# A change to a kernel

A Trainium2 kernel in Tile. Each change is traced through the code before it is run; then its result is given, and at the end why.

## The inputs

From the reference program:

~~~python
D_MODEL = 1024
BATCH = 1
SEQ = 512
DEPTH = 2
GRID_W = 64
CTX_LEN = 256
N_MIXERS = 2
FF_HIDDEN = 2816
RW_HEAD = 64
RW_HEADS = D_MODEL // RW_HEAD
DECAY_LORA = 64
AAA_LORA = 64
GATE_LORA = 160
HY_N_FILT = 2
HY_BANDS = 16
HY_EMB = 2 * HY_BANDS + 1
HY_HID = 64
HY_FAST_DECAY = 0.3
HY_SLOW_DECAY = 1.5
HY_TARGET = 1e-2
NORM_EPS = 1e-6
GN_EPS = 64e-5
N_RWKV = (DEPTH + N_MIXERS - 1) // N_MIXERS
N_HYENA = DEPTH // N_MIXERS
kernel_name = 'hybrid_rwkv7_hyena_diffusion_block'
F32 = jnp.float32
_first_inputs = setup_inputs
~~~

The reference program's inputs, by name, type and shape:

~~~text
x: float32 [1, 512, 1024]
c: float32 [1, 1024]
ctx: float32 [1, 256, 1024]
c_ctx: float32 [1024]
mod_w: float32 [2, 1024, 9216]
mod_b: float32 [2, 9216]
norm_g: float32 [2, 3, 1024]
ffn_w_gu: float32 [2, 2, 1024, 5632]
ffn_w_down: float32 [2, 2, 2816, 1024]
rw_mix: float32 [1, 6, 1024]
rw_w_rkv: float32 [1, 3, 1024, 1024]
rw_w_o: float32 [1, 1024, 1024]
rw_w0: float32 [1, 2, 1024]
rw_w1: float32 [1, 2, 1024, 64]
rw_w2: float32 [1, 2, 64, 1024]
rw_a0: float32 [1, 2, 1024]
rw_a1: float32 [1, 2, 1024, 64]
rw_a2: float32 [1, 2, 64, 1024]
rw_g1: float32 [1, 1024, 160]
rw_g2: float32 [1, 160, 1024]
rw_k_k: float32 [1, 1024]
rw_k_a: float32 [1, 1024]
rw_r_k: float32 [1, 16, 64]
rw_ln_g: float32 [1, 1024]
rw_ln_b: float32 [1, 1024]
hy_w_in: float32 [1, 1024, 3072]
hy_conv_w: float32 [1, 3, 3072]
hy_conv_b: float32 [1, 3072]
hy_f_w1: float32 [1, 33, 64]
hy_f_b1: float32 [1, 64]
hy_f_freq: float32 [1, 2, 64]
hy_f_w2: float32 [1, 64, 64]
hy_f_b2: float32 [1, 64]
hy_f_w3: float32 [1, 64, 2048]
hy_deltas: float32 [1, 2, 1024]
hy_bias: float32 [1, 2, 1024]
hy_w_out: float32 [1, 1024, 1024]
final_g: float32 [1024]
~~~

## The kernel

This version passes the check below. Parts that the changes do not touch are left out, as marked.

~~~python
import math
from contextlib import ExitStack
import numpy as np
import concourse.bass as bass
import concourse.tile as tile
from concourse import mybir
F32 = mybir.dt.float32
F32R = mybir.dt.float32r
I32 = mybir.dt.int32
AF = mybir.ActivationFunctionType
ALU = mybir.AluOpType
AX = mybir.AxisListType
PSUM = bass.MemoryType.PSUM
DRAM = bass.MemoryType.DRAM
P = 128
D = 1024
DT = D // P
F = 2816
FT = F // P
TL = 512
TC = 256
# ... lines 22 to 30 stand in the diff
MXP = 2
MK = {ET.DVE, ET.Activation}
MKN = (2, 2, 2, 2, 0, 3, 3, 2)
MKO = 5
KW = 5
PQ = 3
# ... lines 37 to 49 stand in the diff
HALVES = [(0, TL // 2, "l"), (TL // 2, TL // 2, "l")]
_PV = (
    ["c", "cctx"]
    + [f"modb{i}{k}" for i in range(2) for k in range(9)]
    + [f"ng{i}{s}" for i in range(2) for s in range(3)]
    + ["fg"]
# ... lines 56 to 85 left out
def shape_constants():
    r = np.arange(P)
    parts = {}
    parts["ident"] = np.eye(P)
    parts["bo64"] = (r[:, None] // 64 == r[None] // 64) / 64.0
    sel = np.zeros((P, DT, 16))
    for m in range(DT):
        sel[r, m, 2 * m + r // 64] = 1.0
    parts["sel16"] = sel.reshape(P, P)
    s = r % 64
    t = np.arange(64)
    parts["tri"] = np.stack(
        [s[:, None] < t, s[:, None] <= t, s[:, None] > t, s[:, None] >= t], 1
    ).reshape(P, 2 * P)
    sc = np.ones((P, 6, 65))
    sc[:, :, 0] = 0.0
    parts["scan"] = sc.reshape(P, 390)
    parts["sgn"] = (1.0 - 2.0 * (r % 2)).reshape(P, 1)
    j = 2 * np.arange(16)[None, :, None] + (r // 64)[:, None, None]
    parts["id32"] = (np.arange(32)[None, None, :] == j).reshape(P, 512)
    o = 0
    for n, a in parts.items():
        CST[n] = (o, a.shape[1])
        o += a.shape[1]
    CST["all"] = (0, o)
    cst = np.concatenate([a.astype(np.float32) for a in parts.values()], axis=1)
    selT = np.zeros((48, DT, P), np.float32)
# ... lines 113 to 133 left out
def host_arrays(I):
    I = {k: np.asarray(v) for k, v in I.items()}
    A = {}
    A["xT"] = I["x"][0].T
    A["ctxT"] = I["ctx"][0].T
    v = pv_vectors(I)
    A["pv"] = np.concatenate([v[n].reshape(DT, P).T for n in _PV], axis=1)
    A["mod_w"] = I["mod_w"]
    A["wgu"] = I["ffn_w_gu"].reshape(4, D, 2 * F)
# ... lines 143 to 148 stand in the diff
    A["wa2"] = np.concatenate([wa2, wa2], axis=1)
    A["g1"] = I["rw_g1"][0]
    A["g2"] = I["rw_g2"][0]
    A["win"] = I["hy_w_in"][0]
    A["wout"] = I["hy_w_out"][0]
    A["fw1"] = I["hy_f_w1"][0]
    A["fw2"] = I["hy_f_w2"][0]
    A["fw3"] = I["hy_f_w3"][0]
    A["fsm"] = np.stack(
        [I["hy_f_b1"][0], I["hy_f_freq"][0, 0], I["hy_f_b2"][0], I["hy_f_freq"][0, 1]], axis=1
# ... lines 159 to 164 stand in the diff
        assert a.dtype == np.float32
    return A
class Norm:
    def __init__(self, K, X, i, s, segs):
        self.K, self.X, self.i, self.s, self.segs = K, X, i, s, segs
        self.acc, self.y, self.pb = ([None] * len(segs) for _ in range(3))
    def tile(self, tag, shape, h, bufs=1):
        return self.K.gnp.tile(shape, F32, tag=f"{tag}{h}", name=self.K.nm(tag), bufs=bufs)
    def sq(self, h, m):
        nc = self.K.nc
        o, w, _ = self.segs[h]
        src = self.X[m][:, o : o + w]
# ... lines 177 to 188 left out
        pt = self.K.sps(nt)
# ... lines 190 to 195 left out
    def bcast(self, h):
# ... lines 197 to 200 left out
        pt = self.K.sps(w)
# ... lines 202 to 205 left out
        self.pb[h] = self.tile("nacc", [P, w], h)[:, :w]
        nc.scalar.copy(self.pb[h], pt)
    def scaled(self, h, m, dst, gain):
        o, w, _ = self.segs[h]
# ... lines 210 to 213 left out
    def parts(self, pool, h, m, hi, lo):
        nc = self.K.nc
        o, w, _ = self.segs[h]
        gain, shift = self.mod(h)
        t = pool.tile([P, 512], F32, tag="nx", name=self.K.nm("nx"))[:, :w]
        self.scaled(h, m, t, gain)
        nc.scalar.activation(hi[:, o : o + w], t, AF.Identity, bias=shift[:, m : m + 1])
        nc.vector.scalar_tensor_tensor(
            lo[:, o : o + w], t, shift[:, m : m + 1], hi[:, o : o + w].bitcast(F32), ALU.add, ALU.subtract
        )
    def shifted(self, h, m, t):
        gain, shift = (v[:, m : m + 1] for v in self.mod(h))
        self.K.nc.scalar.activation(t, t, AF.Identity, scale=gain, bias=shift)
class K:
    def __init__(self, tc, A, ctx):
        self.tc, self.nc, self.A, self.ctx = tc, tc.nc, A, ctx
        self.cp = self.pool("const", 1)
        self.psp = None
        self.rawp = None
        self.splp = None
        self.dram = ctx.enter_context(tc.tile_pool(name="scratch", bufs=1, space=DRAM))
        self.bg = []
        self.uid = 0
    def pool(self, name, bufs, ctx=None):
        return (ctx or self.ctx).enter_context(self.tc.tile_pool(name=name, bufs=bufs))
    def psum(self, cx, bufs=8):
        self.psp = cx.enter_context(self.tc.tile_pool(name="psum", bufs=bufs, space=PSUM))
        self.sps = self.ps
    def raw_pool(self, cx, raw=2):
# ... lines 243 to 245 left out
    def split_pool(self, cx, bufs=3, raw=2):
        self.raw_pool(cx, raw)
        self.splp = self.pool("spl", bufs, cx)
    def nm(self, s):
        self.uid += 1
        return f"{s}_{self.uid}"
    def ps(self, w=512):
        return self.psp.tile([P, 512], F32, tag="ps", name=self.nm("ps"))[:, :w]
    def const(self, name, shape, dt=F32):
        return self.cp.tile(shape, dt, tag=name, name=name)
    def consts(self):
        nc, A = self.nc, self.A
        self.pvt = self.const("pv", [P, NPV])
# ... lines 259 to 266 left out
        self.cs = self.const("cs", [P, DT, 2])
        for j, n in enumerate(("c", "cctx")):
            nc.scalar.activation(self.cs[:, :, j], self.pv(n), AF.Silu)
    def c(self, n):
        o, w = CST[n]
        return self.cst[:, o : o + w]
    def pv(self, n):
        return self.pvt[:, PVI[n] : PVI[n] + DT]
# ... lines 275 to 292 left out
    def gate(self, who, i, s):
        return self.der_slot(who, i, s, 1)
# ... lines 295 to 300 left out
        raw = self.modp.tile([P, D], F32, tag="mraw", name=self.nm("mraw"), bufs=self.nmod)
# ... lines 302 to 314 left out
        row = self.modp.tile([2, D], F32, tag="mrow", name=self.nm("mrow"))
        for n in range(2):
            nc.scalar.copy(row[:, n * 512 : (n + 1) * 512], acc[n][:2, :])
        pt = self.ps(2 * DT)
# ... lines 319 to 349 left out
        for _ in range(n):
# ... lines 351 to 359 left out
    def plan(self, loads):
        self.wplan = list(loads)
        self.wq = []
        self.wfetch(self.nraw - 1)
    def wfetch(self, n):
        while self.wplan and len(self.wq) < n:
            src, k, cols, rows = self.wplan.pop(0)
            raw = self.rawp.tile([P, 2048], F32, tag="raw", name=self.nm("raw"))[:rows, : k * cols]
            raw = raw.rearrange("p (a c) -> p a c", a=k)
            self.nc.sync.dma_start(raw, src.rearrange("(a p) c -> p a c", p=rows))
            self.wq.append((raw, k, cols, rows))
    def wload(self):
        raw, n, cols, rows = self.wq.pop(0)
# ... lines 373 to 387 left out
        nc.tensor.matmul(out, wh, xh, start=start, stop=False)
        nc.tensor.matmul(out, wh, xl, start=False, stop=False)
        nc.tensor.matmul(out, wl, xh, start=False, stop=stop)
    def split(self, hi, lo, src, pool=False):
        self.nc.scalar.copy(hi, src)
        (self.nc.gpsimd if pool else self.nc.vector).tensor_tensor(lo, src, hi.bitcast(F32), ALU.subtract)
    def rsqrt(self, pool, v, shape, bufs=None, tags=("rsy", "rst")):
        nc = self.nc
        y = pool.tile(shape, F32, tag=tags[0], name=self.nm("rsy"), bufs=bufs)
        t = pool.tile(shape, F32, tag=tags[1], name=self.nm("rst"), bufs=bufs)
        self.rsqrt_into(y, t, v)
        return y
    def rsqrt_into(self, y, t, v):
        nc = self.nc
        nc.vector.tensor_scalar(y.bitcast(I32), v.bitcast(I32), 1, None, ALU.logical_shift_right)
        nc.vector.tensor_scalar(y.bitcast(I32), y.bitcast(I32), -1, 0x5F3759DF, ALU.mult, ALU.add)
        for _ in range(3):
# ... lines 405 to 411 stand in the diff
            wh, wl = W[m // 2]
            c = slice((m % 2) * P, (m % 2 + 1) * P)
            pt = self.ps(w)
            for k in range(n):
                self.mm3(pt, wh[k][:, c], wl[k][:, c], xh[k][:, o : o + w], xl[k][:, o : o + w], k == 0, k == n - 1)
            post(m, pt, o, w, h)
            nxt.sq(h, m)
        W[0] = self.wload()
# ... lines 420 to 432 stand in the diff
                nxt.stat(0)
            elif p == 1:
                nxt.bcast(0)
    def head(self, pool, tp, nrm, W):
        hh, hl = ([pool.tile([P, W], F32R, tag=f"{n}{m}", name=self.nm(n)) for m in range(DT)] for n in ("hh", "hl"))
        done = set()
        def parts(h):
            if h < len(nrm.segs) and h not in done:
                done.add(h)
                nrm.stat(h)
                nrm.bcast(h)
                for m in range(DT):
                    nrm.parts(tp, h, m, hh[m], hl[m])
        def prods(ws, seg, hs):
            o0, w0, _ = seg
            pts = [self.ps(w0) for _ in ws]
            for h in hs:
                parts(h)
                o, w, _ = nrm.segs[h]
# ... lines 452 to 463 left out
    def ffn(self, X, segs, i, s, f, parts, nrm, nxt, first=None):
        nc, tc = self.nc, self.tc
        W = sum(w for _, w, _ in segs)
        with ExitStack() as cx:
# ... lines 468 to 475 left out
            tp = self.pool("fft", 2, cx)
# ... lines 477 to 488 left out
            def post(m, pt, o, w, h):
                nc.vector.scalar_tensor_tensor(
                    X[m][:, o : o + w], pt, gates[nxt.segs[h][2]][:, m : m + 1], X[m][:, o : o + w], ALU.mult, ALU.add
                )
# ... lines 493 to 499 left out
            for n in parts:
                dh, dl = [], []
                for jp in range(j0, j0 + n, 2):
# ... lines 503 to 507 left out
                    cs = [slice(jj * P, (jj + 1) * P) for jj in range(2)]
# ... lines 509 to 531 left out
                for mp in range(0, DT, 2):
                    wh, wl = self.wload()
                    for m in (mp, mp + 1):
                        c = slice((m % 2) * P, (m % 2 + 1) * P)
                        for o, w, who in segs:
# ... lines 537 to 540 left out
                            nc.vector.scalar_tensor_tensor(
                                X[m][:, o : o + w], pt, gates[who][:, m : m + 1], X[m][:, o : o + w], ALU.mult, ALU.add
                            )
                    self.bg_step(2)
    def scratch(self, name, shape):
        return self.dram.tile(shape, F32, tag=name, name=name)
# ... lines 547 to 556 stand in the diff
        nm = lambda n, x: n + "".join(map(str, x))
        self.S_A = {x: self.scratch(nm("S_A", x), [6, P, NP, 2, 64]) for x in gd}
        self.S_K = {x: self.scratch(nm("S_K", x), [6, P, NP, 2, 64]) for x in gd}
    def head_rows(self, pool, tag, ri, n, nt, pad):
        nc = self.nc
        out = pool.tile([48, nt * P], F32R, tag=tag, name=self.nm(tag), bufs=1)
        pad = pad[:, : nt * 48].rearrange("p (a c) -> p a c", a=nt)
        nc.gpsimd.memset(pad, 0.0)
        for o in (0, 32):
            nc.scalar.copy(pad[:, :, o : o + n], ri)
        for j0 in range(0, nt, 4):
            k = min(4, nt - j0)
            pt = self.ps(k * P)
            for j in range(k):
                nc.tensor.transpose(pt[:48, j * P : (j + 1) * P], pad[:, j0 + j, :], self.ident)
            c = slice(j0 * P, (j0 + k) * P)
            nc.scalar.copy(out[:, c], pt[:48])
            nc.vector.tensor_sub(out[32:48, c], pt[32:48], out[32:48, c].bitcast(F32))
        return out
    def rwkv_proj(self, X, nrm, xclose):
        nc = self.nc
        A = self.A
        for m in range(DT):
            nc.sync.dma_start(self.S_x[m], X[m][:, :TL])
        with ExitStack() as cx:
            self.psq = cx.enter_context(self.tc.tile_pool(name="psq", bufs=PQ, space=PSUM))
# ... lines 583 to 586 left out
            raw = self.rawp.tile([P, 2048], F32, tag="raw", name=self.nm("raw"))[:48, :D]
# ... lines 588 to 637 left out
                    a = xp.tile([P, TA], F32R, tag="xh", name=self.nm("xh"))[:, :W]
                    b = xp.tile([P, TA], F32R, tag="xl", name=self.nm("xl"))[:, :W]
# ... lines 640 to 663 left out
            def first(wh, wl, ccs):
# ... lines 665 to 667 left out
                for q, (o, w, _) in enumerate(both):
# ... lines 669 to 674 left out
                    lo = lambda m: nc.vector.tensor_tensor(
# ... lines 676 to 802 left out
                a = xp.tile([P, TA], F32R, tag="xh", name=self.nm("gh"))[:rows, :TL]
                b = xp.tile([P, TA], F32R, tag="xl", name=self.nm("gl"))[:rows, :TL]
# ... lines 805 to 819 left out
    def rwkv_prep(self, bp):
        nc = self.nc
        cE = 0.5 * math.exp(-0.5)
        W = TA // 2
# ... lines 824 to 826 left out
        def ps(w):
            return self.psq.tile([P, 512], F32, tag="pq", name=self.nm("pq"))[:, :w]
        def T(tag, w=W, bufs=2):
            return bp.tile([P, W], F32, tag=tag, name=self.nm(tag), bufs=bufs)[:, :w]
# ... lines 831 to 874 left out
        def middle(s):
# ... lines 876 to 881 left out
            for d in range(2):
# ... lines 883 to 908 left out
                for hh in range(2):
                    h_ = slice(hh * 64, hh * 64 + 64)
# ... lines 911 to 937 left out
        for i in range(n + 2):
            gens = []
            if 0 <= i - 2:
                gens.append(back(items[i - 2]))
            if 0 <= i - 1 < n:
                gens.append(middle(items[i - 1]))
            if i < n:
                gens.append(front(items[i]))
# ... lines 946 to 959 stand in the diff
        def flat(ap):
            n = len(ap.shape)
            if n == 3:
# ... lines 963 to 981 stand in the diff
            KK = T([P, 2, NP, 2, 64], "KK", 2)
            for hh in range(2):
                nc.gpsimd.memset(AG[hr[1 - hh], :, hh], 0.0)
                nc.sync.dma_start(
                    AG[hr[hh], :, hh].rearrange("p c a s t -> p c (a s t)"),
                    self.S_A[x][c, hr[hh]].rearrange("c p a s t -> p c (a s t)"),
                )
# ... lines 989 to 1029 stand in the diff
            Hu = T([P, NP, 64], "Hu", RKT) if ns == 2 else None
            sc = self.psc.tile([P, NP, 2, 2, 64], F32, tag="sc", name=self.nm("sc"))
            for p_ in range(NP):
                nc.tensor.matmul(
# ... lines 1034 to 1043 stand in the diff
                    ALU.mult,
                )
                if ns == 2:
                    nc.scalar.copy(Hu[h_], sc[h_, :, hh, 1, :])
                    if hh == 1:
                        nc.gpsimd.tensor_tensor(
                            Hu, Hu, tri[:, d, 1].unsqueeze(1).to_broadcast([P, NP, 64]), ALU.mult
# ... lines 1051 to 1053 left out
        def lanes(t):
            Bcc = t["Bc"].rearrange("p c a t -> p (c a) t")
            lin = self.dram.tile([64, 1024], F32, tag=f"lin{t['i'] % 2}", name=self.nm("lin"))
            for hb in range(4):
                nc.sync.dma_start(
                    bass.AP(lin.tensor, lin.offset + hb * 16384, [(32, 32), (1024, 16), (1, 32)]),
                    Bcc[hb * 32 : hb * 32 + 32, :, (hb % 2) * 32 : (hb % 2) * 32 + 32],
                )
            t["lin"] = lin
        def lanes2(t):
            lin = t["lin"]
            L = T([P, 32, 32], "L", 2)
            nc.sync.dma_start(flat(L), bass.AP(lin.tensor, lin.offset, [(0, 2), (1024, 64), (1, 1024)]))
            Dl = T([P, 16, 32], "Dl", 2)
            nc.scalar.copy(flat(Dl), self.c("id32"))
            t["L"] = (L, Dl)
        def invert(t):
# ... lines 1071 to 1128 left out
        def off1(t):
            lrs, hrs, lc, hc = halves(t["d"])
            XTc = t["XT"].rearrange("p c a t -> p (c a) t")
            Bcc = t["Bc"].rearrange("p c a t -> p (c a) t")
            Dlo = T([P, 16, 32], "Dlo", 1)
            NX = Dlo
            px = self.ps().rearrange("p (a t) -> p a t", a=16)
            for hh in range(2):
                nc.vector.transpose(Dlo[lrs[hh]], XTc[lrs[hh], :, lc])
            for cp in range(16):
                for hh in range(2):
                    nc.tensor.matmul(px[hrs[hh], cp], Bcc[lrs[hh], cp, hc], Dlo[lrs[hh], cp], start=True, stop=True)
            for hh in range(2):
                nc.scalar.copy(NX[hrs[hh]], px[hrs[hh]])
            t["NX"] = NX
        def off2(t):
            lrs, hrs, lc, hc = halves(t["d"])
            XTc = t["XT"].rearrange("p c a t -> p (c a) t")
            NX = t["NX"]
            px = self.ps().rearrange("p (a t) -> p a t", a=16)
            for cp in range(16):
                for hh in range(2):
# ... lines 1151 to 1282 stand in the diff
                    return
        def drain(gen):
            for _ in gen:
# ... lines 1286 to 1293 stand in the diff
            if x is not None:
                count[0] += 1
                while count[1] < 2 * N and 2 * count[1] < count[0] + LDA:
# ... lines 1297 to 1429 stand in the diff
            self.rwkv_scratch()
            mp = self.midp = self.pool("mid", 1, cx)
            self.rk32 = mp.tile([P, DT], F32, tag="rk32", name="rk32")
            nc.vector.tensor_scalar(self.rk32, self.pv("r_k"), 32.0, None, ALU.mult)
            self.omka = mp.tile([P, DT], F32, tag="omka", name="omka")
            nc.vector.tensor_scalar(self.omka, self.pv("k_a"), -0.5, 1.0, ALU.mult, ALU.add)
            self.hka = mp.tile([P, DT], F32, tag="hka", name="hka")
# ... lines 1437 to 1441 left out
            for d in range(2):
                nc.vector.tensor_scalar(self.hw0[:, d], self.pv(f"w0{d}"), 0.5, None, ALU.mult)
                nc.vector.tensor_scalar(self.ha0[:, d], self.pv(f"a0{d}"), 0.5, None, ALU.mult)
            self.PC = mp.tile([P, DT, 2, NC], F32, tag="PC", name="PC")
            with ExitStack() as c2:
                mp = self.midp = self.pool("mid2", 1, c2)
                self.midw, self.mida = (
                    [mp.tile([P, TA], F32R, tag=f"{n}{d}", name=f"{n}{d}") for d in range(2)] for n in ("mw", "ma")
# ... lines 1450 to 1464 stand in the diff
        A = self.A
        TWO_PI = 2 * math.pi
        c1 = float(np.float32(6.28125))
        c2 = float(np.float32(np.float32((TWO_PI - c1) * 2**20).astype(np.int32) * 2.0**-20))
        c3 = float(np.float32(TWO_PI - c1 - c2))
        MAGIC = 1.5 * 2**23
        LIM = float(np.nextafter(np.float32(math.pi), np.float32(0)))
        def load(n, shape):
            t = sp.tile(shape, F32, tag=n, name=n)
            nc.sync.dma_start(t, A[n])
            return t
# ... lines 1476 to 1492 left out
        pt = ps()
# ... lines 1494 to 1496 left out
        pt = ps()
# ... lines 1498 to 1500 left out
        wp = mkwp()
        for n in range(2):
            for hf in range(2):
# ... lines 1504 to 1518 left out
                for q in range(2):
                    G = wp.tile([P, 6, 512], F32, tag="G", name=self.nm("G"))
# ... lines 1521 to 1550 left out
        raw = self.rawp.tile([P, 2048], F32, tag="raw", name=self.nm("raw"))[:, : n * cols].rearrange("p (a c) -> p a c", a=n)
# ... lines 1552 to 1556 left out
    def hyena(self, X, nrm, xclose, newX):
        nc = self.nc
        A = self.A
# ... lines 1560 to 1567 left out
        with ExitStack() as cx:
# ... lines 1569 to 1642 left out
            def spectra(n, hf, vt, Z):
                for q in range(2):
                    G = gp.tile([P, 6 - 2 * q, 512], F32, tag=f"G{q}", name=self.nm("G"))
# ... lines 1646 to 1694 left out
            def conv(n, hf):
                Z = {}
# ... lines 1697 to 1720 left out
            def post(m, pt, o, w, h):
                nc.vector.scalar_tensor_tensor(
                    X[m][:, o : o + w], pt, self.gate("l", 1, 1)[:, m : m + 1], X[m][:, o : o + w], ALU.mult, ALU.add
                )
# ... lines 1725 to 1742 left out
def build(tc, A, out):
    with ExitStack() as ctx:
# ... lines 1745 to 1748 left out
        xp = xs.enter_context(tc.tile_pool(name="x0", bufs=1, side="right"))
        X = [xp.tile([P, TA], F32, tag=f"x{m}", name=f"x0{m}") for m in range(DT)]
        box = {"st": xs}
        def open_norm():
            k.gnp = box["st"].enter_context(tc.tile_pool(name="norm", bufs=1, side="right"))
        k.open_norm = open_norm
        open_norm()
        k.nmod = 8
        both = ("l", "c")
        lat = ("l",)
        n0 = Norm(k, X, 0, 0, [LAT, CTX])
        n1 = Norm(k, X, 0, 1, [LAT, CTX])
# ... lines 1761 to 1789 left out
        X, nrm = k.rwkv(X, n1, xs.close, lambda: open_x("x1"))
        k.bg_mods([(1, j, lat) for j in range(5)])
        nxt = Norm(k, X, 1, 0, HALVES)
        k.ffn(X, [LAT], 0, 2, 1, [8, 6, 8], nrm, nxt)
        k.bg_mods([(1, j, lat) for j in range(5, 9)])
        nrm, nxt = nxt, Norm(k, X, 1, 1, HALVES)
        k.ffn(X, [LAT], 1, 0, 2, [8, 6, 8], nrm, nxt)
        X, nrm = k.hyena(X, nxt, box["st"].close, lambda: open_x("x2"))
        nxt = Norm(k, X, None, None, HALVES)
# ... lines 1799 to 1813 left out
~~~

## The check

Each version is built for the chip and then run in the instruction-level simulator with its race detector on. The run must end, and the outputs must be finite and agree with the reference within bounds. A version can fail by a data race, a semaphore race, a deadlock, NaN or inf, wrong values, a read of memory that it has not written, or a refusal by the build. The simulator fills memory that was never written with NaN and refuses most reads of bytes that still belong to an earlier tile. Tile gives a tile its slot at its first write; tiles of one tag take their slots in the order in which the code first writes them, while other ready work may be reordered; a deadlock over slots is found when the kernel is built.

## Change 1, to the kernel above

~~~diff
--- before.py
+++ after.py
@@ -22,9 +22,11 @@
 TA = TL + TC
 NP = 4
 RING = 10
-RKT = 17
-LA = 12
-LDA = 2
+RKT = 18
+LA = 11
+LDA = 1
+SVB = 1
+KLB = 2
 ET = mybir.EngineType
 MS = {ET.PE, ET.DVE}
 NPREP = 1.0
@@ -37,13 +39,12 @@
 WPOOL = True
 PB = 2
 BF16 = mybir.dt.bfloat16
-NBG = 4
+NBG = 2
 ZB = 12
 HFS = 2
 HSK = 3
-NI = ((5, 5, 7, 0), (4, 4, 4, 5))
-PBUF = 2
-PSK = 3
+NI = ((3, 3, 3), (3, 3, 3), (3, 3, 3), (3, 2, 2))
+IO, UQ, O1, O2 = 6, 3, 1, 0
 NC = TA // 64
 LAT = (0, TL, "l")
 CTX = (TL, TC, "c")
@@ -143,6 +144,7 @@
     A["wd"] = I["ffn_w_down"].reshape(4, F, D)
     A["wrkv"] = I["rw_w_rkv"][0]
     A["wo"] = I["rw_w_o"][0]
+    A["lng"] = I["rw_ln_g"]
     A["w1"] = np.concatenate([I["rw_w1"][0, 0], I["rw_w1"][0, 1]], axis=1)
     A["a1"] = np.concatenate([I["rw_a1"][0, 0], I["rw_a1"][0, 1]], axis=1)
     wa2 = np.concatenate([I["rw_w2"][0], I["rw_a2"][0]]).reshape(4, 64, DT, P).transpose(2, 1, 0, 3)
@@ -159,6 +161,7 @@
     )
     A["delt"] = I["hy_deltas"][0].reshape(1, 2 * D)
     A["cst"], A["selT"] = shape_constants()
+    A["selq"] = np.concatenate([A["selT"][4 * q : 4 * q + 32, q * 256 : q * 256 + 256] for q in range(4)])
     A["zT"], A["negt"], A["fdt"], A["idf"] = hyena_constants()
     A = {k: np.ascontiguousarray(a) for k, a in A.items()}
     for a in A.values():
@@ -405,7 +408,7 @@
             nc.vector.tensor_tensor(t, y, y, ALU.mult)
             nc.vector.scalar_tensor_tensor(t, t, -0.5, v, ALU.mult, ALU.mult)
             nc.vector.scalar_tensor_tensor(y, t, 1.5, y, ALU.add, ALU.mult)
-    def tail(self, n, xh, xl, post, nxt, later=None):
+    def tail(self, n, xh, xl, post, nxt, later=None, keep=False):
         W = {}
         def mul(m, h):
             o, w, _ = nxt.segs[h]
@@ -420,13 +423,13 @@
         if later:
             later()
         for m in range(2):
-            for h in range(2):
+            for h in range(1 if keep else 2):
                 mul(m, h)
         for p in (1, 2, 3):
             W[p] = self.wload()
             for m in (2 * p, 2 * p + 1):
                 mul(m, 0)
-        for p in (3, 1, 2):
+        for p in (3, 0, 1, 2) if keep else (3, 1, 2):
             for m in (2 * p, 2 * p + 1):
                 mul(m, 1)
             if p == 3:
@@ -547,10 +550,7 @@
     def rwkv_scratch(self):
         self.S_k = [self.scratch(f"S_k{m}", [P, TA]) for m in range(DT)]
         self.S_r = [self.scratch(f"S_r{m}", [P, TL]) for m in range(DT)]
-        self.S_v = [self.scratch(f"S_v{m}", [P, TL]) for m in range(DT)]
-        self.S_b = [self.scratch(f"S_b{m}", [P, TL]) for m in range(DT)]
-        self.S_g = [self.scratch(f"S_g{m}", [P, TL]) for m in range(DT)]
-        self.S_y = [self.scratch(f"S_y{m}", [P, TL]) for m in range(DT)]
+        self.S_v, self.S_b, self.S_g = (self.scratch(f"S_{n}", [DT, P, TL]) for n in "vbg")
         self.S_x = [self.scratch(f"S_x{m}", [P, TL]) for m in range(DT)]
         self.S_V = [self.scratch(f"S_V{g}", [NC, 2, 64, NP, 64]) for g in range(2)]
         gd = [(g, d, h) for g in range(2) for d in range(2) for h in range(2)]
@@ -946,14 +946,17 @@
             while gens:
                 gens = [x for x in gens if next(x, 0) is None]
                 yield
-    def rwkv_scan(self, cx):
+    def rwkv_scan(self, cx, po):
         nc = self.nc
         pp = self.pool("schk", 1, cx)
         hr = [slice(0, 64), slice(64, P)]
-        selT = pp.tile([48, NP * P], F32R, tag="selT", name="selTs")
-        raw = pp.tile([P, NP, TL], F32, tag="ysum", name=self.nm("raw"))[:48, 0]
-        nc.sync.dma_start(raw, self.A["selT"][:, : NP * P])
-        nc.scalar.copy(selT, raw)
+        ysum = po.tile([P, DT, TL], F32, tag="ysum", name="ysum")
+        selg = po.tile([P, 256], F32, tag="selg", name="selg")
+        nc.sync.dma_start(selg, self.A["selq"])
+        lng = ysum[:, 0, :256]
+        for q in range(4):
+            nc.sync.dma_start(lng[q * 32 : q * 32 + 32], self.A["lng"][:, q * 256 : q * 256 + 256].to_broadcast([32, 256]))
+        nc.gpsimd.tensor_tensor(selg, selg, lng, ALU.mult)
         tri = self.c("tri").rearrange("p (d s t) -> p d s t", d=2, s=2)
         def T(shape, tag, bufs=1):
             return pp.tile(shape, F32, tag=tag, name=self.nm(tag), bufs=bufs)
@@ -963,19 +966,17 @@
                 return ap.rearrange("p a b -> p (a b)")
             return ap.rearrange("p a b c -> p (a b c)")
         blocks = []
-        for g in range(2):
-            for b in range(3):
-                for d in range(2):
-                    bo = ([8, 0, 4] if d == 0 else [8, 4, 0])[b]
-                    chs = [bo + j for j in (range(4) if d == 0 else range(3, -1, -1))]
-                    blocks.append(dict(i=len(blocks), g=g, d=d, b=b, chs=chs))
-        pairs = [(t, j) for t in blocks for j in range(2)]
-        lines = [[(t, ci) for t in blocks if t["d"] == d for ci in range(4)] for d in range(2)]
+        for b in range(6):
+            for d in range(2):
+                o = (8, 10, 0, 2, 4, 6)[b] if d == 0 else (10, 8, 6, 4, 2, 0)[b]
+                blocks.append(dict(i=len(blocks), d=d, b=b, chs=[o, o + 1] if d == 0 else [o + 1, o]))
+        pairs = [(t, g) for t in blocks for g in range(2)]
+        lines = [[(t, ci) for t in blocks if t["d"] == d for ci in range(2)] for d in range(2)]
+        M = len(lines[0])
         def load(i):
-            t, j = pairs[i]
-            g, d = t["g"], t["d"]
-            ch = min(t["chs"][2 * j : 2 * j + 2])
-            ns = 2 if ch < 8 else 1
+            t, g = pairs[i]
+            d = t["d"]
+            ch = min(t["chs"])
             x = (g, d, ch // 6)
             c = slice(ch % 6, ch % 6 + 2)
             AG = T([P, 2, 2, NP, 2, 64], "AG", RING)
@@ -989,41 +990,41 @@
             nc.sync.dma_start(
                 KK.rearrange("p c a s t -> p c (a s t)"), self.S_K[x][c].rearrange("c p a s t -> p c (a s t)")
             )
-            t.setdefault("ld", {})[j] = (ch, AG, KK)
-        def load_v(t, ci):
-            v = t.setdefault("v", {})[ci] = T([P, 2, NP, 64], f"SV{t['d']}", 2)
+            t.setdefault("ld", {})[g] = (ch, AG, KK)
+        def load_v(t, g, ci):
+            v = t.setdefault("v", {})[g, ci] = T([P, 2, NP, 64], f"SV{t['d']}{g}", SVB)
             for hh in range(2):
                 nc.sync.dma_start(
                     v[hr[1 - hh], hh].rearrange("p a v -> p (a v)"),
-                    self.S_V[t["g"]][t["chs"][ci], hh].rearrange("s a v -> s (a v)"),
+                    self.S_V[g][t["chs"][ci], hh].rearrange("s a v -> s (a v)"),
                 )
-        def load_k(t, ci):
+        def load_k(t, g, ci):
             ch = t["chs"][ci]
-            k = t.setdefault("k", {})[ci] = T([P, NP, 2, 64], f"KL{t['d']}", 2)
+            k = t.setdefault("k", {})[g, ci] = T([P, NP, 2, 64], "KL", KLB)
             nc.sync.dma_start(
                 k.rearrange("p a s t -> p (a s t)"),
-                self.S_K[t["g"], t["d"], ch // 6][ch % 6].rearrange("p a s t -> p (a s t)"),
+                self.S_K[g, t["d"], ch // 6][ch % 6].rearrange("p a s t -> p (a s t)"),
             )
-        def keys(t, ci):
-            k = t["k"][ci]
+        def keys(t, g, ci):
+            k = t["k"][g, ci]
             kt = self.ps()
             for p_ in range(NP):
                 nc.tensor.transpose(kt[:, p_ * P : (p_ + 1) * P], k[:, p_].rearrange("p s t -> p (s t)"), self.ident)
-            KT = t.setdefault("KT", {})[ci] = T([P, NP, 2, 64], f"KT{t['d']}", 2)
+            KT = t.setdefault("KT", {})[g, ci] = T([P, NP, 2, 64], "KT", 2)
             nc.scalar.copy(flat(KT), kt)
         ev = []
         def evacs(n):
             for _ in range(n):
                 if ev:
                     ev.pop(0)()
-        def stage_a(t, ci):
+        def stage_a(t, g, ci):
             d = t["d"]
             ch = t["chs"][ci]
-            j = ci // 2
-            ch0, AG, KK = t["ld"][j]
+            ch0, AG, KK = t["ld"][g]
             c = ch - ch0
+            u = 2 * g + ci
             ns = 2 if ch < 8 else 1
-            if ci == 0:
+            if u == 0:
                 t["Bc"] = T([P, 4, NP, 64], "Bc", 3)
                 t["ops"] = {}
             Bc = t["Bc"]
@@ -1034,10 +1035,10 @@
                     sc[:, p_, :, :ns, :], KK[:, c, p_].rearrange("p s t -> p (s t)"), AG[:, c, :, p_, :ns, :],
                     start=True, stop=True,
                 )
-            t["ops"][ci] = (AG[:, c], Hu)
+            t["ops"][g, ci] = (AG[:, c], Hu)
             def evac(hh):
                 h_, o_ = hr[hh], hr[1 - hh]
-                nc.scalar.copy(Bc[h_, ci], sc[h_, :, hh, 0, :])
+                nc.scalar.copy(Bc[h_, u], sc[h_, :, hh, 0, :])
                 nc.scalar.copy(AG[o_, c, hh, :, :ns], sc[o_, :, hh, :ns, :])
                 nc.gpsimd.tensor_tensor(
                     AG[o_, c, hh, :, :ns], AG[o_, c, hh, :, :ns], tri[o_, d, :ns].unsqueeze(1).to_broadcast([64, NP, ns, 64]),
@@ -1151,132 +1152,124 @@
                     nc.tensor.matmul(px[lrs[hh], cp], NX[hrs[hh], cp], XTc[hrs[hh], cp, hc], start=True, stop=True)
             for hh in range(2):
                 nc.scalar.activation(XTc[lrs[hh], :, hc], px[lrs[hh]], AF.Copy, scale=-1.0)
-        st = {}
-        pss = [self.psp.tile([P, 512], F32, tag=f"pss{d}", name=f"pss{d}", bufs=1) for d in range(2)]
-        psy = [self.psp.tile([P, 256], F32, tag=f"psy{d}", name=f"psy{d}", bufs=1) for d in range(2)]
-        def carry(t, ci):
-            g, d, ch = t["g"], t["d"], t["chs"][ci]
-            SV = t["v"][ci]
+        S = {}
+        pss, psy = ([self.psp.tile([P, 2, NP, 64], F32, tag=f"{n}{d}", name=f"{n}{d}", bufs=1) for d in range(2)] for n in ("pss", "psy"))
+        def carry(t, g, ci):
+            d, ch = t["d"], t["chs"][ci]
+            SV = t["v"][g, ci]
             if t["b"] == 0 and ci == 0:
-                st["S", d] = None
+                S[d, g] = None
                 for hh in range(2):
                     nc.gpsimd.memset(SV[hr[hh], hh], 0.0)
                 return
-            Sn, pch = st["S", d]
+            Sn, pch = S[d, g]
             pci = pch if d == 0 else ch
             pc = self.PC[:, g * NP : (g + 1) * NP, d, pci : pci + 1]
             for hh in range(2):
                 nc.vector.tensor_mul(SV[hr[hh], hh], Sn[hr[hh]], pc[hr[hh]].to_broadcast([64, NP, 64]))
             nc.gpsimd.tensor_tensor(Sn, Sn, pc.to_broadcast([P, NP, 64]), ALU.mult)
-        def rhs(t, ci):
-            SV, (AG, Hu) = t["v"][ci], t["ops"][ci]
-            rp = pss[t["d"]][:, :256].rearrange("p (a v) -> p a v", a=NP)
+        def rhs(t, g, ci):
+            SV, (AG, Hu) = t["v"][g, ci], t["ops"][g, ci]
+            rp = pss[t["d"]][:, g]
             for p_ in range(NP):
                 for hh in range(2):
                     nc.tensor.matmul(rp[hr[hh], p_], AG[:, hh, p_, 0], SV[:, hh, p_], start=True, stop=True)
             R = t["R"] = T([P, NP, 64], f"RHS{t['d']}", 1)
             nc.scalar.copy(R, rp)
             if t["chs"][ci] < 8:
-                yp = t["yp"] = psy[t["d"]].rearrange("p (a t) -> p a t", a=NP)
+                yp = psy[t["d"]][:, g]
                 for p_ in range(NP):
                     for hh in range(2):
-                        nc.tensor.matmul(yp[hr[hh], p_], SV[:, hh, p_], AG[:, hh, p_, 1], start=p_ == 0, stop=False)
-        def solve(t, ci):
-            SV, R = t["v"][ci], t["R"]
-            up = pss[t["d"]][:, :256].rearrange("p (a v) -> p a v", a=NP)
+                        nc.tensor.matmul(yp[hr[hh], p_], SV[:, hh, p_], AG[:, hh, p_, 1], start=g == 0 and p_ == 0, stop=False)
+        def solve(t, g, ci):
+            SV, R = t["v"][g, ci], t["R"]
+            up = pss[t["d"]][:, g]
             for p_ in range(NP):
                 for hh in range(2):
-                    nc.tensor.matmul(up[hr[hh], p_], t["XT"][hr[hh], ci, p_], R[hr[hh], p_], start=True, stop=True)
+                    nc.tensor.matmul(up[hr[hh], p_], t["XT"][hr[hh], 2 * g + ci, p_], R[hr[hh], p_], start=True, stop=True)
             for hh in range(2):
                 nc.scalar.activation(SV[hr[hh], hh], up[hr[hh]], AF.Copy, scale=-1.0)
-        def advance(t, ci):
+        def advance(t, g, ci):
             d, ch = t["d"], t["chs"][ci]
-            UV, (AG, Hu), KT = t["v"][ci], t["ops"][ci], t["KT"][ci]
-            sp = pss[t["d"]][:, :256].rearrange("p (a v) -> p a v", a=NP)
+            UV, (AG, Hu), KT = t["v"][g, ci], t["ops"][g, ci], t["KT"][g, ci]
+            sp = pss[d][:, g]
             for p_ in range(NP):
                 for hh in range(2):
                     nc.tensor.matmul(sp[hr[hh], p_], KT[:, p_, hh], UV[:, hh, p_], start=True, stop=True)
-            if st["S", d] is None:
-                Sn = T([P, NP, 64], f"Sn{d}", 1)
+            if S[d, g] is None:
+                Sn = T([P, NP, 64], f"Sn{d}{g}", 1)
                 nc.vector.tensor_copy(Sn, sp)
             else:
-                Sn = st["S", d][0]
+                Sn = S[d, g][0]
                 nc.vector.tensor_add(Sn, sp, Sn)
-            st["S", d] = (Sn, ch)
+            S[d, g] = (Sn, ch)
             if ch < 8:
-                yp = t["yp"]
+                yp = psy[d][:, g]
                 for p_ in range(NP):
                     for hh in range(2):
                         h_ = hr[hh]
-                        nc.tensor.matmul(yp[h_, p_], UV[h_, hh, p_], Hu[h_, p_], start=False, stop=p_ == NP - 1)
-                if t["b"] == 1 and d == 0 and ci == 0:
-                    st["y"] = T([P, NP, TL], "ysum", 1)
-                ys = st["y"][:, :, ch * 64 : ch * 64 + 64]
-                if (ch <= 4) == (d == 0):
-                    nc.scalar.copy(ys, yp)
-                else:
-                    nc.vector.tensor_add(ys, ys, yp)
-        def skew(gens, every=1):
-            live = []
-            gens = list(gens)
-            n = 0
-            while gens or live:
-                if gens and n % every == 0:
-                    live.append(gens.pop(0))
-                n += 1
-                live = [x for x in live if next(x, 0) is None]
+                        nc.tensor.matmul(yp[h_, p_], UV[h_, hh, p_], Hu[h_, p_], start=False, stop=g == 1 and p_ == NP - 1)
+                if g == 1:
+                    ys, yp = ysum[:, :, ch * 64 : ch * 64 + 64], psy[d].rearrange("p g a t -> p (g a) t")
+                    if (ch <= 4) == (d == 0):
+                        nc.scalar.copy(ys, yp)
+                    else:
+                        nc.vector.tensor_add(ys, ys, yp)
+        bo64 = self.c("bo64")
+        sel = self.c("sel16")
+        def post(chs, wp):
+            cs = [slice(ch * 64, ch * 64 + 64) for ch in chs]
+            n = len(chs)
+            ys = [ysum[:, :, c] for c in cs]
+            w = lambda tag, shape=[P, DT, 64], bufs=1: wp.tile(shape, F32, tag=tag, name=self.nm(tag), bufs=bufs)
+            def loads(c):
+                v, bn, gt = w("pv"), w("psq", bufs=2), w("pg")
+                for dst, src in ((v, self.S_v), (bn, self.S_b), (gt, self.S_g)):
+                    nc.sync.dma_start(dst, src[:, :, c].rearrange("m p t -> p m t"))
+                nc.gpsimd.tensor_tensor(v, v, bn, ALU.mult)
+                nc.gpsimd.tensor_tensor(v, v, self.pv("ln_b").unsqueeze(2).to_broadcast([P, DT, 64]), ALU.add)
+                return v, gt
+            first = loads(cs[0])
+            sqs = []
+            for j, y in enumerate(ys):
+                pt = self.ps()
+                nc.tensor.matmul(pt, bo64, y, start=True, stop=True)
                 yield
-        def post(g, ysum):
-            W = TL // 2
-            vp = pss[1][:, 256:288].rearrange("p (j c) -> p j c", j=4)
-            bo64 = self.c("bo64")
-            sel = self.c("sel16").rearrange("p (m c) -> p m c", c=16)
-            w3 = lambda tag: T([P, W], tag, PBUF)
-            def centre(m):
+                nc.vector.tensor_sub(y, y, pt.rearrange("p (m t) -> p m t", m=DT))
+                sqs.append(w("psq", bufs=2))
+                nc.scalar.activation(sqs[j], y, AF.Square)
+                yield
+            vp = self.ps(n * 64)
+            for j, sq in enumerate(sqs):
+                for q in range(4):
+                    for i in range(2):
+                        nc.tensor.matmul(
+                            vp[q * 32 : q * 32 + 32, j * 64 : j * 64 + 64], sel[:, 16 * i : 16 * i + 32], sq[:, 2 * q + i],
+                            start=i == 0, stop=i == 1,
+                        )
+            yield
+            v, ri, t = (w(x, [P, P])[:, : n * 64] for x in ("pvv", "pvy", "pvt"))
+            nc.vector.tensor_scalar(v, vp, 1.0 / 64, 64e-5, ALU.mult, ALU.add)
+            self.rsqrt_into(ri, t, v)
+            yield
+            for j, y in enumerate(ys):
+                v, gt = first if j == 0 else loads(cs[j])
                 pt = self.ps()
-                nc.tensor.matmul(pt, bo64, ysum[:, m], start=True, stop=True)
-                yield
-                nc.vector.tensor_sub(ysum[:, m], ysum[:, m], pt)
-                yield
-                sqs = [w3("py"), w3("pv")]
-                for hf in range(2):
-                    nc.scalar.activation(sqs[hf], ysum[:, m, hf * W : (hf + 1) * W], AF.Square)
-                yield
-                for hf in range(2):
-                    for j in range(2):
+                for i in range(2):
+                    for q in range(4):
+                        h_ = slice(q * 32, q * 32 + 32)
+                        m = 2 * q + i
                         nc.tensor.matmul(
-                            vp[:, hf * 2 + j, 2 * m : 2 * m + 2], sqs[hf][:, j * P : (j + 1) * P], sel[:, 0, :2],
+                            pt[:, m * 64 : m * 64 + 64], selg[h_, i * P : (i + 1) * P], ri[h_, j * 64 : j * 64 + 64],
                             start=True, stop=True,
                         )
                 yield
-            yield from skew([centre(m) for m in range(NP)])
-            v = T([P, 32], "pvv", 1)
-            nc.vector.tensor_scalar(v, vp.rearrange("p j c -> p (j c)"), 1.0 / 64, 64e-5, ALU.mult, ALU.add)
-            ri = self.rsqrt(pp, v, [P, 32], bufs=1, tags=("pvy", "pvt")).rearrange("p (j c) -> p j c", j=4)
-            ri = self.head_rows(pp, "pvr", ri, 8, 4, T([P, 192], "pvp"))
-            yield
-            def finish(m, hf):
-                mg = g * NP + m
-                mc = slice(mg, mg + 1)
-                c = slice(hf * W, (hf + 1) * W)
-                y, v, gt, bn = (w3("p" + n) for n in "yvgb")
-                for dst, src in ((v, self.S_v), (gt, self.S_g), (bn, self.S_b)):
-                    nc.sync.dma_start(dst, src[mg][:, c])
-                yield
-                nc.gpsimd.tensor_tensor(v, v, bn, ALU.mult)
-                pt = self.ps(W)
-                nc.tensor.matmul(pt, selT[:, m * P : (m + 1) * P], ri[:, c], start=True, stop=True)
-                yield
-                nc.vector.tensor_mul(y, ysum[:, m, c], pt)
-                yield
-                nc.scalar.activation(y, y, AF.Identity, bias=self.pv("ln_b")[:, mc], scale=self.pv("ln_g")[:, mc])
+                nc.vector.tensor_mul(y, y, pt.rearrange("p (m t) -> p m t", m=DT))
                 yield
                 nc.vector.tensor_add(y, y, v)
                 yield
                 nc.vector.tensor_mul(y, y, gt)
-                nc.sync.dma_start(self.S_y[mg][:, c], y)
                 yield
-            yield from skew([finish(m, hf) for m in range(NP) for hf in range(2)], PSK)
         def step(gen, n):
             for _ in range(n):
                 if next(gen, 0) == 0:
@@ -1286,8 +1279,7 @@
                 pass
         N = len(blocks)
         none = iter(())
-        nxt = iter([(t, ci) for t in blocks for ci in range(4)])
-        ld = iter(range(2 * N))
+        nxt = iter([(t, g, ci) for t in blocks for g in range(2) for ci in range(2)])
         count = [0, 0]
         def scores():
             x = next(nxt, None)
@@ -1297,133 +1289,94 @@
                     load(count[1])
                     count[1] += 1
                 stage_a(*x)
-        inv = [none]
-        def inverse(t):
-            lanes(t)
-            lanes2(t)
-            t["inv"] = invert(t)
-        def istep(n):
-            step(inv[0], n)
         def uninverse(t):
             drain(t["inv"])
             unlane(t)
             unlane2(t)
+        def item(n, ahead=0):
+            k, c = divmod(n, 4)
+            d, g = divmod(c, 2)
+            pos = k - d + ahead
+            return (lines[d][pos][0], g, lines[d][pos][1]) if 0 <= pos < M and n >= 0 else None
         load(0)
-        load(1)
-        count[1] = 2
-        for t, ci in lines[0][:2] + lines[1][:2]:
-            load_v(t, ci)
-            load_k(t, ci)
-        for n in range(4):
-            scores()
-            evacs(2)
-        inverse(blocks[0])
-        inv[0] = blocks[0]["inv"]
-        for n in range(LA - 4):
-            scores()
-            evacs(2)
-            istep(8)
-            if n == 3:
-                inverse(blocks[1])
-            if n == 4:
-                uninverse(blocks[0])
-                inv[0] = blocks[1]["inv"]
-        inverse(blocks[2])
-        off1(blocks[0])
-        off2(blocks[0])
+        count[1] = 1
+        for d in range(2):
+            for g in range(2):
+                x = (lines[d][0][0], g, lines[d][0][1])
+                load_v(*x)
+                carry(*x)
+        ready = {39: (4, 5), 43: (3, 6), 47: (2, 7), 49: (1,)}
         bg = none
-        carry(*lines[0][0])
-        keys(*lines[0][0])
-        load_k(*lines[0][2])
-        M = len(lines[0])
-        at = lambda d, n: lines[d][n] if 0 <= n < M else None
-        for k in range(M + 3):
-            a, b, pb = at(0, k), at(1, k - 2), at(1, k - 3)
-            ev_k = k % 2 == 0
-            bq = lambda q: blocks[q] if q < N else None
-            offq = None if ev_k else bq((k + 1) // 2)
-            unq = bq((k + 2) // 2) if ev_k else None
-            newq = bq((k + LA // 2 - 1) // 2) if (k + LA // 2 - 1) % 2 == 0 else None
-            n1, n2, n3, n4 = NI[k % 2]
-            cur = bq((k + 2) // 2 if ev_k else (k + 3) // 2)
-            inv[0] = cur["inv"] if cur else none
-            if a:
-                rhs(*a)
-            istep(n1)
-            if pb:
-                advance(*pb)
-                if at(1, k - 1):
-                    load_v(*at(1, k - 1))
-            if b:
-                carry(*b)
-            if pb and pb[0]["b"] == 2 and pb[1] == 3:
-                bg = post(pb[0]["g"], st["y"])
-            step(bg, NBG)
-            if a:
-                solve(*a)
-            istep(n2)
+        block = lambda n: blocks[n // 4] if 0 <= n // 4 < N else None
+        for n in range(-LA, 4 * M + 5):
+            p, x = item(n - 1), item(n)
+            inv = block(n + IO)
+            ni = NI[(n + IO) % 4] if inv else (0, 0, 0)
+            inv = inv["inv"] if inv else none
+            if n in ready:
+                drain(bg)
+                bg = post(ready[n], po)
+            if p:
+                solve(*p)
+            step(inv, ni[0])
+            if x:
+                rhs(*x)
             step(bg, NBG)
             scores()
-            if b:
-                keys(*b)
-                if at(1, k):
-                    load_k(*at(1, k))
+            step(inv, ni[1])
             evacs(1)
-            if b:
-                rhs(*b)
-            if offq:
-                off1(offq)
+            if (n + O1) % 4 == 0 and block(n + O1):
+                off1(block(n + O1))
+            if (n + O2) % 4 == 0 and block(n + O2):
+                off2(block(n + O2))
             evacs(1)
-            istep(n3)
-            if unq:
-                uninverse(unq)
             step(bg, NBG)
-            if a:
-                if a[0]["b"] == 1 and a[1] == 0:
-                    drain(bg)
-                advance(*a)
-                if at(0, k + 2):
-                    load_v(*at(0, k + 2))
-            if at(0, k + 1):
-                carry(*at(0, k + 1))
-            if offq:
-                off2(offq)
-            if b:
-                solve(*b)
-            istep(n4)
+            if p:
+                advance(*p)
+            step(inv, ni[2])
+            y = item(n - 1, 1)
+            if p and y:
+                load_v(*y)
+                carry(*y)
+            if x:
+                keys(*x)
+            if item(n + KLB - 1):
+                load_k(*item(n + KLB - 1))
             step(bg, NBG)
-            scores()
-            if at(0, k + 1):
-                keys(*at(0, k + 1))
-                if at(0, k + 3):
-                    load_k(*at(0, k + 3))
-            evacs(2)
-            if newq:
-                inverse(newq)
+            if (n + IO) % 4 == UQ and block(n + IO):
+                uninverse(block(n + IO))
+            if (n + LA + 1) % 4 == 0 and block(n + LA):
+                t = block(n + LA)
+                lanes(t)
+                lanes2(t)
+                t["inv"] = invert(t)
         drain(bg)
-    def out_proj(self, X, i, w, nxt):
+        return ysum, lambda wp: post((0,), wp)
+    def rwkv_out(self, X, w, nxt, ysum, post):
         nc = self.nc
         with ExitStack() as cx:
             self.psum(cx)
-            self.split_pool(cx, 6)
+            self.split_pool(cx, 8)
             yp = self.pool("oy", 1, cx)
-            tp = self.pool("ot", 2, cx)
-            self.plan([(w[:, mp * P : (mp + 2) * P], DT, 2 * P, P) for mp in range(0, DT, 2)])
-            yh, yl = [], []
+            wp = self.pool("op", 1, cx)
+            self.plan((w[:, mp * P : (mp + 2) * P], DT, 2 * P, P) for mp in range(0, DT, 2))
+            yh, yl = ([yp.tile([P, TL], F32R, tag=f"y{n}{m}", name=f"y{n}{m}") for m in range(DT)] for n in "hl")
+            def parts(h):
+                o, w, _ = nxt.segs[h]
+                c = slice(o, o + w)
+                for m in range(DT):
+                    self.split(yh[m][:, c], yl[m][:, c], ysum[:, m, c])
+            parts(0)
+            for _ in post(wp):
+                pass
+            parts(1)
             for m in range(DT):
                 nc.sync.dma_start(X[m], self.S_x[m])
-                t = tp.tile([P, TL], F32, tag="yt", name=self.nm("yt"))
-                nc.sync.dma_start(t, self.S_y[m])
-                a = yp.tile([P, TL], F32R, tag=f"yh{m}", name=self.nm("yh"))
-                b = yp.tile([P, TL], F32R, tag=f"yl{m}", name=self.nm("yl"))
-                self.split(a, b, t)
-                yh.append(a)
-                yl.append(b)
-            def post(m, pt, o, w, h):
+            def post(m, pt, o, w, h=None):
                 nc.vector.scalar_tensor_tensor(
-                    X[m][:, o : o + w], pt, self.gate("l", i, 1)[:, m : m + 1], X[m][:, o : o + w], ALU.mult, ALU.add
+                    X[m][:, o : o + w], pt, self.gate("l", 0, 1)[:, m : m + 1], X[m][:, o : o + w], ALU.mult, ALU.add
                 )
-            self.tail(DT, yh, yl, post, nxt)
+            self.tail(DT, yh, yl, post, nxt, keep=True)
     def rwkv(self, X, nrm, xclose, newX):
         nc = self.nc
         with ExitStack() as cx:
@@ -1450,15 +1403,16 @@
                 )
                 self.selT = mp.tile([48, D], F32R, tag="selT", name="selT")
                 self.rwkv_proj(X, nrm, xclose)
+            po = self.pool("post", 1, cx)
             with ExitStack() as c2:
                 self.psc = c2.enter_context(self.tc.tile_pool(name="pscore", bufs=1, space=PSUM))
                 self.psum(c2, 2)
                 with self.tc.manual_schedule(engines=MS):
-                    self.rwkv_scan(c2)
-        X = newX()
-        self.open_norm()
-        nxt = Norm(self, X, 0, 2, HALVES)
-        self.out_proj(X, 0, self.A["wo"], nxt)
+                    ysum, post = self.rwkv_scan(c2, po)
+            X = newX()
+            self.open_norm()
+            nxt = Norm(self, X, 0, 2, HALVES[::-1])
+            self.rwkv_out(X, self.A["wo"], nxt, ysum, post)
         return X, nxt
     def hyena_filters(self, fd, sp, mkwp, ps):
         nc = self.nc
~~~

### Trace

1. Hunks, in order.
- Constants: RKT 18, LA 11, LDA 1, SVB 1, KLB 2, NBG 2, a new NI table, IO=6, UQ=3, O1=1, O2=0.
- Host: adds `lng` and `selq`, the latter [128, 256].
- `tail`: `keep` defers half 1 of m=0,1 to the end.
- Scratch: S_v, S_b and S_g become one [DT, P, TL] tile each; S_y is removed.
- Scan head: `ysum` [P, 8, 512] and `selg` move to the new pool `po`.
- Blocks: 12 blocks of 2 chunks; `pairs` are (block, g).
- Loads: tags `SV{d}{g}` (1 slot), `KL` (2), `KT` (2).
- `stage_a`: index u = 2g+ci.
- `pss`, `psy`: [P, 2, NP, 64], one bank each; new start/stop flags on `yp`.
- `post`: rewritten per chunk, with new PSUM matmuls through `sel` and `selg`.
- Main loop: rewritten over n.
- `rwkv_out` and `rwkv`: split from `ysum`, `HALVES[::-1]`, moved inside `cx`.

2. PSUM budget. `sc` is 4·2·2·64·4 = 4096 B, 2 banks. `ps` has 2 banks, `pss` 2, `psy` 2 (each 2·4·64·4 = 2048 B). The total is 8 and fits.

3. Do the prologue indices hold? M=12, N=12, and n runs from -11 to 52. Score number n+11 is issued at n, so block q is scored at n=4q-11..4q-8. `lanes` fires when (n+12)%4==0 on block(n+11); n=-8 gives 3//4=0, after the fourth score. The `inv` lookup block(n+6) is None for n=-11..-7 (negative floor) and block 0 at n=-6, after `t["inv"]` is set at -8. `uninverse` of block q falls at n=4q-3, `off1` at 4q-1, `off2` at 4q. For d=0, block 2b first appears at n=8b and is solved at 8b+1, after `off2` at 8b. For d=1, block 2b+1 first appears at n=8b+6, with `off2` at 8b+4. The lookups close.

4. Loads. At n=-11, count[0]=1 and 2·1<2 is false, so pair 0 serves the score. At n=-9, count[0]=3: 2<3 was already true at n=-10, so pair 1 is loaded. Pair p is first scored at n=2p-11 and last read at the `advance`/`rhs` of its items. Pair 2 (block 1, g=0) is loaded at n=-8 and last read by `rhs` at n=10. Pair 12 is loaded at n=12, so the ring of 10 has that slot free. Pair 3 is last read at n=11, and pair 13 is loaded at 14. Pair 0 is read up to n=4, and pair 10 is loaded at 8. No slot cycle shows.

5. `KL` and `KT`. `load_k(item(n+1))` at n=-1 loads item 0 before `keys` at n=0. `KT` of item n is read by `advance` at n+1, which precedes `keys(item(n+1))`. Two slots suffice. `SV` with one slot: `load_v(y)` follows `advance(p)` on the same tag, and `carry` follows it. That order releases the slot first.

6. Does `psy` keep its accumulation? For one (d, pos): `rhs` g=0 at n has start on p_=0 for each hh, clearing the bank's bits on quadrants 0-1 and then 2-3. At n+1, `rhs` g=1 writes columns 256..511 with start=False onto clear bits and overwrites, then `advance` g=0 adds onto set bits. At n+2, `advance` g=1 adds and the whole bank is read. The next start on that bank comes at n+4. The Trainium skill, PSUM — Partial Sum Buffer, gives this idiom for disjoint columns, so the values hold.

7. First writer of `ysum`. d=0 position of chunk ch is 4+ch, at k=4+ch; d=1 position is 11-ch, at k=12-ch. For ch=4 both have k=8, and d=0 goes first (n=33 against 35), so it copies. For ch=5, d=1 has k=7 and copies. For ch=3, d=0 has k=7 and copies. This matches `(ch <= 4) == (d == 0)`. The `lng` use of `ysum[:, 0, :256]` is read by GpSimd before these writes, under tile dependencies.

8. `ready`. Chunk 4 finishes at n=36 and chunk 5 at n=38 (k=9, item 37), so 39 is late enough. Chunk 3 finishes at 40 and chunk 6 at 42, before 43. Chunk 2 finishes at 44 and chunk 7 at 46, before 47. Chunk 1 finishes at 48, before 49. Chunk 0 finishes at 52 and goes to `rwkv_out`, where `parts(0)` covers columns 256..511 first. All timings close.

9. Variance matmuls. `vp[q*32 : q*32+32, ...]` takes `sel[:, 16*i : 16*i+32]` over all 128 rows, which is one row tile and four column tiles. In that window for i=0, columns 0,1 select m=0 and columns 18,19 select m=1. For i=1, columns 2,3 and 20,21 are set. So rows 0..3 of each quadrant hold the four heads, and rows 18..21 hold duplicates. All 32 rows are written. `selq` rows come from `selT[4q : 4q+32]`, whose fill is left out, so the duplicates' weight cannot be settled.

10. Can the broadcast matmuls share one bank? `pt = self.ps()` is one [P, 512] tile, one bank. The loop reads:
`pt[:, m*64 : m*64+64], selg[h_, i*P : (i+1)*P], ri[h_, j*64 : j*64+64]` with `h_ = slice(q*32, q*32+32)`.
- i=0: q=0 uses rows 0-31 and columns 0..63, q=1 rows 32-63 and columns 128..191, q=2 rows 64-95 and columns 256..319, q=3 rows 96-127 and columns 384..447.
- i=1 repeats this at columns 64, 192, 320, 448.

Each matmul has K=32 from a different start partition, hence a different row tile, and each writes all 128 output partitions, hence all four quadrants of the same bank. They stand back to back on TensorE; the `yield` comes only after both loops. The Trainium skill, TensorE: Matmul & The Clock Gate, states that matmuls in distinct row groups run concurrently. The PSUM page states that two TensorE writes from different row tiles of one tiling mode into one bank and quadrant collide, and its rule is to guard PSUM by bank and quadrant, not by address. Two TensorE instructions get queue order only, and no line places a wait between them. This is a bank conflict, first at the finish stage of `post((4, 5))` after n=39.

11. The other row-tiled matmuls differ. `solve` pairs hh=0 and hh=1 rows with outputs on `hr[hh]`, which are disjoint quadrants. In `advance`, the K=64 `yp` writes also split by `h_`. The removed code's broadcast used one row range, `selT[:48]`, so step 10's pattern is new.

12. Slots in `post`. `psq` has 2 slots: `bn`, then `sqs[0]`, then `sqs[1]` after the GpSimd multiply frees `bn`; the second `bn` follows the variance matmuls. `pv` and `pg` for j=1 wait on the j=0 add and multiply, issued earlier. `vp` holds one `ps` slot across a single yield before its reader. No cycle is visible.

13. `tail` with `keep`: W[0] stays live to the end, 4 loads against `split_pool(cx, 8)`. The body of `wload` is left out. The SBUF total cannot be formed; `po` adds about 26 KiB while the old `ysum` and post tags leave `pp`.

14. Weighing. Indices, slots and accumulation flags close. The four-row-tile writes into one bank in step 10 occur on every run of `post` with nothing ordering them. An SBUF refusal would come earlier but is not shown by the printed lines. The forecast is a PSUM bank conflict reported as a data race.

Verdict before the run: it fails with a data race (chance of passing: 22 in 100).

### Result

The version failed with a data race.

~~~text
PsumBankConflict: PSUM bank conflict (core 0): PE WRITE(ps_1836_13126) and the earlier PE WRITE(ps_1836_13126) both use PSUM bank 6, partitions 0-31, and nothing orders them: the earlier instruction is PE instruction #6985 and engine PE is only synchronized with PE instructions through #6960. PSUM collision: two Tensor Engine matmuls from different row tiles (stationary operands at SBUF partitions 0 and 32, tiling mode 32x128) write the same PSUM bank quadrant (partitions 0-127 and 0-127) without ordering. The PE array runs different row tiles of one tiling mode concurrently; on trn2 this is NRT error 1004 (PSUM_COLLISION) at 4 or more fp32 columns per matmul and silently wrong sums at 1-2 columns.
Prior Instruction I-13127 :  PE Matmult wait:S[Activation_49]>=1133 out=[dt.float32@ps_1836_13126_set:[[512, 128], [1, 64]]] in=[dt.float32@pvy_1833_13078_set:[[128, 32], [1, 64]], dt.float32@selg_8408_set:[[256, 32], [1, 128]]] start_tensor_calc=True stop_tensor_calc=True tile_size=(32, 128) tile_position=(0, 0) 
Current Instruction I-13128 :  PE Matmult out=[dt.float32@ps_1836_13126_set+128:[[512, 128], [1, 64]]] in=[dt.float32@pvy_1833_13078_set+4096:[[128, 32], [1, 64]], dt.float32@selg_8408_set+8192:[[256, 32], [1, 128]]] start_tensor_calc=True stop_tensor_calc=True tile_size=(32, 128) tile_position=(32, 0) 
~~~

## Trying a fix

Step 10 found this: I-13127 and I-13128 are its q=0 and q=1 matmuls of `selg` with `ri` (`pvy`), row tiles 0 and 32, both into `ps_1836_13126` in bank 6. Each row tile needs its own `ps` tile, read before its slot is reused.

~~~diff
--- before.py
+++ after.py
@@ -1255,16 +1255,15 @@
             for j, y in enumerate(ys):
                 v, gt = first if j == 0 else loads(cs[j])
-                pt = self.ps()
-                for i in range(2):
-                    for q in range(4):
-                        h_ = slice(q * 32, q * 32 + 32)
-                        m = 2 * q + i
+                for q in range(4):
+                    h_ = slice(q * 32, q * 32 + 32)
+                    yq = y[:, 2 * q : 2 * q + 2]
+                    pt = self.ps(P)
+                    for i in range(2):
                         nc.tensor.matmul(
-                            pt[:, m * 64 : m * 64 + 64], selg[h_, i * P : (i + 1) * P], ri[h_, j * 64 : j * 64 + 64],
+                            pt[:, i * 64 : i * 64 + 64], selg[h_, i * P : (i + 1) * P], ri[h_, j * 64 : j * 64 + 64],
                             start=True, stop=True,
                         )
-                yield
-                nc.vector.tensor_mul(y, y, pt.rearrange("p (m t) -> p m t", m=DT))
-                yield
+                    nc.vector.tensor_mul(yq, yq, pt.rearrange("p (m t) -> p m t", m=2))
+                    yield
                 nc.vector.tensor_add(y, y, v)
                 yield
~~~

Each `ps` tile now takes matmuls of one row tile only, and a slot's next writer waits for the `tensor_mul` that read it, which waited for its matmuls. No tile is held across a `yield`, so two slots still suffice. A two-chunk `post` grows from 14 to 18 yields, under the 24 steps of four iterations, and `drain(bg)` covers the rest. The remaining risk is a second fault in `rwkv_out`, which the failing run had not reached. Chance of passing: 85 in 100.

The patched version passed the check.

The pass confirms the cause and cures the fault, though the patched version was not run on a chip: every `pt` now has one row tile, and its slot is reused only after its `tensor_mul`. It gives up the shared bank and the single multiply per chunk; with two `ps` slots, q=2 waits for q=0's multiply. "No tile is held across a `yield`" fits only these tiles: the centring `pt` and `vp` still are.

## Why change 1 failed

The deciding rule comes from the message and from the Trainium skill, PSUM — Partial Sum Buffer: different row tiles of one tiling mode run concurrently and must not write one bank and quadrant at the same time, even at disjoint columns, and queue order does not separate them. At 64 columns per matmul this is error 1004 on trn2, so a chip would be harmed too (not run). Before the change the broadcast read `selT` and `ri` over one row range, hence one row tile.

The trace in hindsight. Step 10 decided it, down to the rows, the columns and the output partitions. That the pair belongs to `post((4, 5))` is likely; the message names no chunk.

Steps 1 and 13 are wrong about `tail`: with `keep` the last loop runs over `(3, 0, 1, 2)`, so half 1 of m=0,1 comes right after m=6,7, and W[0] is last read there. It is W[1] and W[2] that are read after it. Step 4 names `advance` as a possible last reader of a pair; `advance` unpacks `AG` but does not read it, so the last reader is `rhs`. Neither slip touches the verdict.

The build succeeded, which settles step 13's open SBUF total and the slot checks of steps 4, 5 and 12. Step 9 left the weight of the duplicates open because the `selT` fill is left out; the patched version keeps `selq` and agrees with the reference in the simulator.

To carry over. When a change issues matmuls of different row tiles (operands that start at different partitions among 0, 32, 64 and 96) of one tiling mode with no wait that orders them, check whether their outputs share a PSUM bank and quadrant; neither queue order nor disjoint columns of one PSUM tile separates them.
